# A change to a kernel

A Trainium2 kernel in raw Bass. Each change is traced through the code before it is run; then its result is given, and at the end why.

## The inputs

From the reference program:

~~~python
D_MODEL = 1024
BATCH = 1
SEQ = 256
DEPTH = 1
PLE_DIM = 256
D_FF = 2816
FFN_RES_WEIGHT = 0.5
NORM_EPS = 1e-6
Q_BLOCK = 128
MLA_HEADS = 8
MLA_NOPE = 64
MLA_ROPE = 32
MLA_QK = MLA_NOPE + MLA_ROPE
MLA_V = 64
Q_LORA = 384
KV_LORA = 256
ROPE_BASE = 10000.0
SB_HEADS = 8
SB_HEAD_DIM = 64
SB_WIDTH = SB_HEADS * SB_HEAD_DIM
MLA_WIDTH = MLA_HEADS * MLA_V
COL_CQ = Q_LORA
COL_CKV = KV_LORA
COL_KROPE = MLA_ROPE
COL_SB = 3 * SB_WIDTH
COL_GATES = 2 * D_MODEL
IN_COLS = COL_CQ + COL_CKV + COL_KROPE + COL_SB + COL_GATES
SPLITS = list(np.cumsum([COL_CQ, COL_CKV, COL_KROPE, COL_SB])[:])
DEPTH_2 = 2
N_A_LAYERS = DEPTH_2 // 2
N_B_LAYERS = DEPTH_2 - N_A_LAYERS
N_HEADS = 16
HEAD_DIM = 64
N_KV_GROUPS = 4
HEADS_PER_GROUP = N_HEADS // N_KV_GROUPS
D_FF_2 = 4 * D_MODEL
CONV_WIDTH = 3
CMP_BLOCK = 32
CMP_STRIDE = 16
SEL_BLOCK = 64
SEL_TOP_N = 16
WINDOW = 512
PHI_HIDDEN = 256
N_BUCKETS = 32
MAX_DISTANCE = 128
EPS = 1e-6
NEG_INF = -1e30
FORCED_SCORE = 1e9
def setup_inputs(seed=0):
    out = dict(first_inputs(seed))
    for name, value in second_inputs(seed + 1).items():
        if name != "x":
            out[name + "_2"] = value
    return out
def setup_inputs(seed=0):
    import zlib
    import numpy as np
    out = dict(_drawn_inputs(seed))
    spreads = {}
    factors = {'ffn1_norm': 5.319,
     'mix_norm': 4.787,
     'q_latent_norm': 8.0,
     'kv_latent_norm': 8.0,
     'q_head_norm': 8.0,
     'k_head_norm': 8.0,
     'ffn2_norm': 16.116,
     'ple_norm': 200.0,
     'kv_norm_2': 10.466,
     'cmp_pe_k_2': 200.0,
     'cmp_pe_v_2': 155.781,
     'rel_bias_2': 9.742,
     'norm_mix_2': 3.404,
     'norm_mlp_2': 8.0,
     'p': 5.334,
     'w_ple_gate': 7.445,
     'w_ple_proj': 5.198}
    for name, (base, spread) in spreads.items():
        noise = np.random.default_rng([zlib.crc32(name.encode()), seed]).standard_normal(out[name].shape)
        drawn = base * np.exp(spread * noise) if base else spread * noise
        out[name] = __import__('jax').numpy.asarray(drawn.astype(out[name].dtype))
    for name, factor in factors.items():
        out[name] = (out[name] * factor).astype(out[name].dtype)
    return out
~~~

## The kernel

This version passes the check below. Parts that the changes do not touch are left out, as marked.

~~~python
from contextlib import ExitStack
import numpy as np
import concourse.bass as bass
from concourse import mybir
F32 = mybir.dt.float32
F32R = mybir.dt.float32r
BF16 = mybir.dt.bfloat16
I32 = mybir.dt.int32
ALU = mybir.AluOpType
ACT = mybir.ActivationFunctionType
AX = mybir.AxisListType
P = 128
S = 256
D = 1024
KT = D // P
# ... lines 16 to 19 left out
RING = 3
CH = 2048
HEADS, NOPE, ROPE = 8, 64, 32
QK = NOPE + ROPE
# ... lines 24 to 36 stand in the diff
    C[_name] = _at
# ... lines 38 to 43 stand in the diff
           ("blk_v", 1), ("o_nsa", 4), ("mlp1", 4)]
PC, NP, _at = {}, {}, 0
for _name, _n in _pieces:
    PC[_name], NP[_name] = _at, _n
    _at += _n
_small = [("ffn1", 8), ("mix", 8), ("c_q", 3), ("c_kv", 2), ("ffn2", 8), ("ple", 8), ("mix0", 8),
          ("mlp0", 8), ("kv", 8), ("mix1", 8), ("mlp1", 8), ("final", 8), ("conv_w", 24),
# ... lines 51 to 58 left out
CN, _at = {}, 0
for _name, _n in _const:
    CN[_name] = _at
    _at += _n
N_CONST = _at
ACC, TURN, SUMS = 0, 4, 7
# ... lines 65 to 85 left out
class Steps:
    def __init__(self, eng, sem):
        self.eng, self.sem, self.n = eng, sem, 0
    def inc(self, ins):
        ins.then_inc(self.sem, 1)
        self.n = self.n + 1
    def wait(self):
        self.eng.wait_ge(self.sem, self.n)
    def done(self, ins):
        self.inc(ins)
        self.wait()
def program(nc, x_t, p_t, positions, weights, small, consts, rel_bias, bias_rows, bias_skew, out):
    with ExitStack() as ctx:
        def sb(name, shape, dt=F32):
            return ctx.enter_context(nc.sbuf_tensor(name, shape, dt))
        def sem(name):
            return ctx.enter_context(nc.semaphore(name))
        bank = ctx.enter_context(nc.psum_tensor("bank", [P, 8, 512], F32))
        raw = sb("raw", [P, RING, CH])
# ... lines 105 to 111 stand in the diff
        x_f, y_f = sb("x_f", [P, KT, S]), sb("y_f", [P, KT, S])
        y_hl = sb("y_hl", [P, KT, 2, S], F32R)
        hidden = nc.alloc_sbuf_tensor_at("hidden", [P, 2 * MF, 2, S], F32R, offset=over)
        second = sb("second", [P, 2, 2, S])
        x_h, x_l = x_hl[:, :, 0, :], x_hl[:, :, 1, :]
        y_h, y_l = y_hl[:, :, 0, :], y_hl[:, :, 1, :]
        sq = sb("sq", [P, KT, S])
        hid_f = sb("hid_f", [P, 2, S])
        t_exp, t_a, t_b, r_sb = sb("t_exp", [P, S]), sb("t_a", [P, S]), sb("t_b", [P, S]), sb("r_sb", [P, S])
        t_ab = sb("t_ab", [P, 2, S])
        r_lat = sb("r_lat", [P, 2, S])
        r_tok = sb("r_tok", [P, 2, 2])
        t_m = sb("t_m", [P, S])
        sv = sb("sv", [P, 2, 512])
        mv = sb("mv", [P, 2, 512])
        par = sb("par", [P, N_SMALL])
        con = sb("con", [P, N_CONST])
        ones = sb("ones", [P, P])
        zeros = sb("zeros", [P, 512], BF16)
        relb = sb("relb", [33, 16])
# ... lines 132 to 138 stand in the diff
        x_in, small_in, con_in, relb_in, pos_in, p_in = (
            sem("x_in"), sem("small_in"), sem("con_in"), sem("relb_in"), sem("pos_in"), sem("p_in"))
        setup = sem("setup")
        sq_ready, ss_ready, ms_ready, r0_ready = sem("sq_ready"), sem("ss_ready"), sem("ms_ready"), sem("r0_ready")
        op_hi, op_lo = sem("op_hi"), sem("op_lo")
        second_out, sig_in = sem("second_out"), sem("sig_in")
        ffn_sig, hid_full, hid_hi, hid_lo = sem("ffn_sig"), sem("hid_full"), sem("hid_hi"), sem("hid_lo")
        acc_ready, h_upd, drained = sem("acc_ready"), sem("h_upd"), sem("drained")
        dve_step, act_step = sem("dve_step"), sem("act_step")
        ab_ready, sum_ready, r_ready, rt_mm, conv_full = (
            sem("ab_ready"), sem("sum_ready"), sem("r_ready"), sem("rt_mm"), sem("conv_full"))
        rope_ang, rope_sin = sem("rope_ang"), sem("rope_sin")
        sv_done, qk_raw, ss_head = sem("sv_done"), sem("qk_raw"), sem("ss_head")
        rq_mm, rq_done = sem("rq_mm"), sem("rq_done")
        r_head, bc_ready, normed, rot_ready, rope_cos, roped = (
            sem("r_head"), sem("bc_ready"), sem("normed"), sem("rot_ready"), sem("rope_cos"), sem("roped"))
        m_scores, m_max, m_exp, m_prob, m_pt, m_ptc, m_pv = (
            sem("m_scores"), sem("m_max"), sem("m_exp"), sem("m_prob"), sem("m_pt"), sem("m_ptc"), sem("m_pv"))
        s_z, s_abs, s_min, s_ln, s_l, s_e, s_x, s_a, s_pv = (
            sem("s_z"), sem("s_abs"), sem("s_min"), sem("s_ln"), sem("s_l"), sem("s_e"), sem("s_x"), sem("s_a"),
            sem("s_pv"))
        merged_done = sem("merged_done")
        ple_sig = sem("ple_sig")
        bias_ready, bias_out, bias_in = sem("bias_ready"), sem("bias_out"), sem("bias_in")
        bias_mm = sem("bias_mm")
        gates_done, ple_raw, g_raw = sem("gates_done"), sem("ple_raw"), sem("g_raw")
        kv_done, blk_ready = sem("kv_done"), sem("blk_ready")
# ... lines 166 to 171 stand in the diff
            sem("n_scores"), sem("n_max"), sem("n_exp"), sem("n_prob"), sem("n_pt"), sem("n_ptc"), sem("n_ptd"),
            sem("n_pv"))
        y_ready, stored = sem("y_ready"), sem("stored")
        def col(name, i=0, n=1):
# ... lines 176 to 178 left out
        ident = cst("ident", P)
        flat = lambda t: t[:, :, :].rearrange("p a b -> p (a b)")
        x_flat, sq_flat, y_flat = flat(x_f), flat(sq), flat(y_f)
        x_hlf = x_hl[:, :, :, :].rearrange("p a b c -> p (a b c)")
        x_hf, x_lf = x_hlf[:, 0:KT * S], x_hlf[:, KT * S:2 * KT * S]
        two = lambda ap: ap.rearrange("p (a b) -> p a b", a=2)
        r_two = r_sb[:, :].rearrange("p (a b) -> p a b", a=1).to_broadcast([P, 2, S])
        m_p = [x_flat[:, 384 * i:384 * i + 384] for i in range(2)]
        m_t = [x_flat[:, 768 + 384 * i:1152 + 384 * i] for i in range(2)]
        s_t1 = x_flat[:, 1536:1920]
        s_t2, s_m, s_lm = (sq_flat[:, 384 * i:384 * i + 384] for i in range(3))
        s_p = [sq_flat[:, 1152 + 384 * i:1536 + 384 * i] for i in range(2)]
        v_cmp = mv[:, 0, 0:64]
        c_stat = mv[:, 1, 160:288].rearrange("p (a q h) -> p a q h", a=4, q=2)
        k_cmp = mv[:, 1, 0:64].rearrange("p (j e n) -> p j e n", j=2, e=2)
# ... lines 194 to 202 stand in the diff
        cos_part = (v_pad[64:96, :, 0:S], t_ab[64:96, :, :])
        z_bank = (1, 3)
        sb_q, sb_k = y_f[:, 0:4, :], y_f[:, 4:8, :]
        gate = gate_or_bias
        lat_raw = heads[:, 0:5, :]
# ... lines 208 to 214 stand in the diff
        block = ctx.enter_context(nc.Block())
        @block.sync
        def _(sp):
            sp.dma_start(h[:, :, :], x_t).then_inc(x_in, 16)
            sp.dma_start(par[:, :], small).then_inc(small_in, 16)
            for c in range(RING):
                sp.dma_start(raw[:, c, :], weights[c]).then_inc(raw_landed[c], 16)
            sp.dma_start(con[:, :], consts).then_inc(con_in, 16)
            sp.dma_start(relb[0:32, :], rel_bias).then_inc(relb_in, 16)
            sp.dma_start(pos_i[64:96, :], positions.partition_broadcast(32)).then_inc(pos_in, 16)
            with sp.Fori(1, N_CHUNKS // RING) as i:
                for j in range(RING):
                    sp.wait_ge(lo_split, RING * i + (j - RING + 1))
# ... lines 228 to 233 left out
        def _(pool):
# ... lines 235 to 240 left out
            def low(stage):
                b = HID[stage]
                for j in range(UPS[stage]):
                    pool.wait_ge(hid_hi, b + j + 1)
                    if stage in ("ffn1", "ffn2"):
                        at, src = slice(j, j + 1), hid_f[:, 0:1, :]
                    else:
                        at, src = slice(2 * j, 2 * j + 2), hid_f[:, :, :]
# ... lines 249 to 269 left out
            pool.dma_start(heads[:, 0:2, :], p_t).then_inc(p_in, 16)
            pool.wait_ge(p_in, 16)
            low("ffn2")
            low("mlp0")
            pool.wait_ge(chunk_used, C["mlp0"] + 2 * MF)
            toeplitz = bass.AP(tensor=bias_skew, offset=P - 1, ap=[[LINE, P], [P * SKEW, G_HEADS], [1, S]])
            pool.dma_start(gate_or_bias[:, :, :], toeplitz).then_inc(bias_in, 16)
# ... lines 277 to 282 stand in the diff
            st = Steps(act, act_step)
            def split(c, s, turn):
                act.wait_ge(raw_landed[s], 16 * turn)
                nc.scalar.activation(w_hi[:, s, :], raw[:, s, :], ACT.Copy).then_inc(hi_split, 1)
            def nxt(c):
                if c + RING < N_CHUNKS:
                    act.wait_ge(chunk_used, c + 1)
                    split(c + RING, c % RING, (c + RING) // RING + 1)
# ... lines 291 to 297 left out
            def hi(dst, src, full_sem=None, full_value=None, free=None):
                if full_sem is not None:
                    act.wait_ge(full_sem, full_value)
                if free is not None:
                    act.wait_ge(chunk_used, free)
                nc.scalar.activation(dst, src, ACT.Copy).then_inc(op_hi, 1)
# ... lines 304 to 428 left out
            def m_front(hd):
                act.wait_ge(m_max, hd + 1)
                for q in range(2):
                    c = slice(0, 128) if q == 0 else slice(128, 384)
                    o = 4 * (hd % 2) + q
                    nc.scalar.activation(m_p[hd % 2][:, c], m_p[hd % 2][:, c], ACT.Exp, scale=q_scale[:, q, hd:hd + 1],
                                         bias=stat[:, 8 + o:9 + o], accum_out=stat[:, 16 + o:17 + o]).then_inc(m_exp, 1)
# ... lines 436 to 501 left out
            c = C["kv_raw"]
            nxt(c)
            for j in range(4):
# ... lines 505 to 551 stand in the diff
            downs("mlp1", "final", None)
        @block.vector
        def _(dve):
            st = Steps(dve, dve_step)
            V = nc.vector
            def split(s, count):
                dve.wait_ge(hi_split, count)
                V.tensor_tensor(w_lo[:, s, :], raw[:, s, :], w_hi[:, s, :].bitcast(F32), ALU.subtract).then_inc(lo_split, 1)
            def nxt(c):
                if c + RING < N_CHUNKS:
                    split(c % RING, c + RING + 1)
# ... lines 563 to 572 left out
            def rsqrt(name, ss, rows=slice(0, P), width=D, r_out=None, last=None):
# ... lines 574 to 579 left out
                ins = V.scalar_tensor_tensor(out=r_out, in0=t_a[rows, :], scalar=1.5, in1=t_exp[rows, :],
# ... lines 581 to 585 left out
            def gained_lo(dst, src, hi_part, name, a, b):
                made[0] += 1
                dve.wait_ge(op_hi, made[0])
                for t in range(a, b):
                    ins = V.scalar_tensor_tensor(out=dst[:, t - a, :], in0=src[:, t - a, :], scalar=col(name, t),
# ... lines 591 to 912 left out
            def conv_turn(i):
                st.n = i * 8 + n
                for j in range(2):
# ... lines 916 to 920 left out
                    for k in range(3):
                        tap = 2 - k
                        w = par[:, bass.ds(i * 2 + (SM["conv_w"] + 8 * tap + j), 1)]
                        src = v_pad[:, j, tap:tap + S]
# ... lines 925 to 954 left out
            for w in range(2):
# ... lines 956 to 961 left out
                for half in range(2):
                    for e in range(2):
                        rows = slice(64 * half, 64 * half + 64)
                        src = t_ab[64 * e:64 * e + 64, :, :].rearrange("p a (n l) -> p l a n", l=16)
                        dst = y_flat[rows, 960 * w:960 * w + 960].rearrange("p (l g n) -> p l g n", l=16, g=4)
                        for t in range(2):
                            ins = V.tensor_tensor(dst[:, :, 2 * t + e, :], src[:, :, t, half:half + NCMP],
# ... lines 969 to 974 left out
            for w in range(2):
                dve.wait_ge(chunk_used, C["k_att"] + w + 1)
                V.tensor_tensor((n_ks, n_kw)[w], two(bank[:, (6, 0)[w], :]), r_two, ALU.mult).then_inc(kv_done, 1)
                nxt(C["k_att"] + w)
            dve.wait_ge(rt_mm, 2)
            st.done(V.tensor_copy(r_tok[:, 0, :], bank[:, SUMS, 0:256:128]))
            for w in range(2):
                dve.wait_ge(chunk_used, C["v_att"] + w + 1)
                for t in range(2):
                    V.tensor_scalar((n_vs, n_vw)[w][:, t, :], bank[:, (1, 2)[w], t * 256:t * 256 + 256],
                                    r_tok[:, 0, t:t + 1], None, ALU.mult).then_inc(kv_done, 1)
# ... lines 986 to 999 stand in the diff
            dve.wait_ge(g_sig, 1)
# ... lines 1001 to 1073 stand in the diff
                        st.done(V.tensor_reduce(by_head(c_sum[:, q, :]), c, AX.X, ALU.add))
                    st.done(V.reciprocal(c_rec, c_sum))
                    for q in range(2):
                        g0 = nsa_g[:, q, 0:48:3].rearrange("p (g t) -> p t g", g=4)
                        st.done(V.tensor_tensor(by_head(c_fac[:, q, :]), by_head(c_rec[:, q, :]), g0, ALU.mult))
# ... lines 1079 to 1086 stand in the diff
            factor("mlp1")
            st.done(V.tensor_tensor(t_b[:, :], r_sb[:, :], r_sb[:, :], ALU.mult))
            ups("mlp1")
            downs("mlp1", 1.0, "final", None, None)
            factor("final")
            for t in range(KT):
                ins = V.scalar_tensor_tensor(out=x_f[:, t, :], in0=h[:, t, :], scalar=col("final", t),
# ... lines 1094 to 1097 left out
        def _(pe):
            mm = nc.tensor.matmul
# ... lines 1100 to 1103 left out
            def wide(out_, s, c, m, x, start, stop):
                kw = dict(skip_group_check=True)
# ... lines 1106 to 1109 left out
            def pair(s, bk, x, pieces=None):
                if pieces is None:
                    for t in range(2):
                        for k in range(KT):
                            last = product(bank[:, bk, t * S:(t + 1) * S], s, k * 256 + t * P, P, x[:, k, :, :],
                                           k == 0, k == KT - 1)
                    return last
                n = NP[pieces]
                for p in range(n):
                    pe.wait_ge(op_lo, PC[pieces] + p + 1)
                    for t in range(2):
                        for k in range(KT // n * p, KT // n * (p + 1)):
                            last = product(bank[:, bk, t * S:(t + 1) * S], s, k * 256 + t * P, P, x[:, k, :, :],
                                           k == 0 and t == 0, k == KT - 1, skip_group_check=True)
                return last
# ... lines 1125 to 1144 left out
            def tokens(s, bk, width, kts, x, base, first, last_):
                for t in range(2):
                    for n, k in enumerate(kts):
                        tok = slice(t * P, t * P + P)
                        c = base + n * width if isinstance(base, int) else base[n]
                        o = bk(t)
                        a, b = x[:, k, 0, tok], x[:, k, 1, tok]
                        wh, wl = w_hi[:, s, c:c + width], w_lo[:, s, c:c + width]
                        kw = dict(skip_group_check=True)
                        mm(o, a, wh, start=first and n == 0, stop=False, **kw)
                        mm(o, a, wl, start=False, stop=False, **kw)
                        ins = mm(o, b, wh, start=False, stop=last_ and n == len(kts) - 1, **kw)
                return ins
# ... lines 1158 to 1291 left out
            for hd in range(HEADS + 1):
# ... lines 1293 to 1308 left out
                if hd >= 1:
# ... lines 1310 to 1323 left out
                    cols = slice(g * 64, g * 64 + 64)
# ... lines 1325 to 1336 left out
            for half in range(2):
                for w in range(2):
# ... lines 1339 to 1341 left out
                    for o in range(4):
                        dst = bank[:, 4 * half + 2 * w + o // 2, (o % 2) * S:(o % 2) * S + S]
# ... lines 1344 to 1368 left out
            with pe.Fori(1, 4) as i:
                for j in range(3):
                    arrived(i * 3 + (c + j + 1))
                    pe.wait_ge(drained, i * 3 + (DRAIN["conv"] + j - 2))
                    pair((c + j) % RING, TURN + j, x_hl).then_inc(chunk_used, 1)
# ... lines 1374 to 1379 left out
            pair(c % RING, TURN + 1, x_hl).then_inc(chunk_used, 1)
            project("k_att", [6, 0], x_hl, None)
            transposed_factors(2, r_sb)
            for w in range(2):
                c = C["v_att"] + w
# ... lines 1385 to 1498 stand in the diff
NSA_ORDER = [(2 * (t // 4) + e) * 4 + t % 4 for t in range(8) for e in range(2)]
def make_constants():
    c = np.zeros((P, N_CONST), np.float32)
    def put(name, a, row=0):
        c[row:row + a.shape[0], CN[name]:CN[name] + a.shape[1]] = a
# ... lines 1504 to 1528 left out
def pack_weights(w):
# ... lines 1530 to 1535 left out
    def rows(a, kt=None):
        return a.reshape(-1, P, a.shape[1]).transpose(1, 0, 2)
    def pairs(a):
        for n in range(0, a.shape[1], 256):
            add(rows(a[:, n:n + 256]))
# ... lines 1541 to 1563 left out
    for half in range(2):
# ... lines 1565 to 1574 left out
    for i in range(4):
        for a, b in ((tile(1, 2 * i), tile(2, 2 * i)), (tile(1, 2 * i + 1), tile(2, 2 * i + 1)),
                     (tile(0, 2 * i), tile(0, 2 * i + 1))):
            add(rows(np.concatenate([a, b], 1)))
    pairs(w["a_w_out_2"][0])
    mlp(w["mlp_w1_2"][0], w["mlp_w2_2"][0])
# ... lines 1581 to 1590 stand in the diff
    assert out.shape == (N_CHUNKS, P, CH), out.shape
    return out
def pack_small(w):
    s = np.zeros((P, N_SMALL), np.float32)
    s_cols = lambda v: v.reshape(-1, P).T
# ... lines 1596 to 1609 left out
def kernel(**inputs):
# ... lines 1611 to 1613 left out
    tok = lambda a: np.ascontiguousarray(a.T.reshape(-1, P, S).transpose(1, 0, 2))
# ... lines 1615 to 1633 left out
~~~

## The check

Each version is built for the chip and then run in the instruction-level simulator with its race detector on. The run must end, and the outputs must be finite and agree with the reference within bounds. A version can fail by a data race, a semaphore race, a deadlock, NaN or inf, wrong values, a read of memory that it has not written, or a refusal by the build. The simulator fills memory that was never written with NaN and refuses most reads of bytes that still belong to an earlier tile.

## Change 1, to the kernel above

~~~diff
--- before.py
+++ after.py
@@ -24,13 +24,14 @@
 NCMP = S // 16 - 1
 NVALID0 = 7
 G_HEADS = 16
+PAIRS = G_HEADS // 2
 LINE = 384
 SKEW = LINE + 1
 UPDATES = 4
 _sizes = [("ffn1", FF + FF // 2), ("latent", 3), ("sb_q", 2), ("sb_k", 2), ("sb_v", 2), ("q_up", 2),
           ("kv_up", 1), ("gates", 8), ("branch", 4), ("w_out", 4), ("ffn2", FF + FF // 2),
           ("ple_gate0", 1), ("ple_proj", 1), ("ple_gate", 3), ("conv_in", 12), ("conv_out", 4), ("mlp0", 2 * MF),
-          ("kv_raw", 2), ("k_att", 2), ("v_att", 2), ("nsa_q", 4), ("nsa_gate", 1), ("phi", 4),
+          ("kv_raw", 2), ("k_att", 2), ("v_att", 2), ("nsa_q0", 1), ("nsa_gate", 1), ("phi", 4), ("nsa_q", 3),
           ("nsa_out", 4), ("mlp1", 2 * MF)]
 C, _at = {}, 0
 for _name, _n in _sizes:
@@ -38,6 +39,9 @@
     _at += _n
 N_CHUNKS = _at
 assert N_CHUNKS % RING == 0
+NSA_Q = [C["nsa_q0"]] + [C["nsa_q"] + j for j in range(3)]
+NSA_Q_BANK = (6, 7, 6, 0)
+PHI_BANK = (5, 0)
 PLE_GATE = [C["ple_gate0"]] + [C["ple_gate"] + j for j in range(3)]
 _pieces = [("ffn1", 4), ("mix", 8), ("c_q", 2), ("c_kv", 1), ("o", 4), ("merged", 4), ("ffn2", 4), ("p", 1),
            ("ple", 8), ("mix0", 4), ("conv", 4), ("mlp0", 4), ("kv", 8), ("mix1", 4), ("blk_k", 1),
@@ -105,7 +109,10 @@
         w_hl = sb("w_hl", [P, RING, 2, CH], F32R)
         w_hi, w_lo = w_hl[:, :, 0, :], w_hl[:, :, 1, :]
         h = sb("h", [P, KT, S])
+        x_at = nc.sbuf_base
         x_hl = sb("x_hl", [P, KT, 2, S], F32R)
+        nsa_t = nc.alloc_sbuf_tensor_at("nsa_t", [P, 2, 2, 768], F32, offset=x_at)
+        nsa_p = nc.alloc_sbuf_tensor_at("nsa_p", [P, 4, S], F32, offset=x_at + 2 * 2 * 768 * 4)
         over = nc.sbuf_base
         gate_or_bias = sb("gate_or_bias", [P, 16, S])
         heads = sb("heads", [P, 16, S])
@@ -132,7 +139,7 @@
         bias_1d = sb("bias_1d", [16, 384])
         pos_i, rope_tab = sb("pos_i", [P, S], I32), sb("rope_tab", [P, 2, S])
         v_pad = sb("v_pad", [P, 2, S + 2])
-        stat = sb("stat", [P, 64])
+        stat = sb("stat", [P, 96])
         raw_landed = [sem(f"raw_landed{i}") for i in range(RING)]
         hi_split, lo_split, chunk_used = sem("hi_split"), sem("lo_split"), sem("chunk_used")
         first_hi, first_lo = sem("first_hi"), sem("first_lo")
@@ -166,6 +173,7 @@
         phi_t = sem("phi_t")
         phi_sig, phi_hid, phi_mm, cmp_done = sem("phi_sig"), sem("phi_hid"), sem("phi_mm"), sem("cmp_done")
         q_done, g_sig = sem("q_done"), sem("g_sig")
+        n_rec, n_near, n_ptx = sem("n_rec"), sem("n_near"), sem("n_ptx")
         c_scores, c_sub, c_exp, c_prob, c_pt, c_ptc = (
             sem("c_scores"), sem("c_sub"), sem("c_exp"), sem("c_prob"), sem("c_pt"), sem("c_ptc"))
         n_scores, n_max, n_exp, n_prob, n_pt, n_ptc, n_ptd, n_pv = (
@@ -194,9 +202,9 @@
         nsa_g = mv[:, 1, 64:160].rearrange("p (a b) -> p a b", a=2)
         cmp_hid = sv[:, 0, 0:240].rearrange("p (w k n) -> p w k n", w=2, k=2)
         phi_h = sv[0:60, 1, :].rearrange("p (w n) -> p w n", w=2)
-        n_pa = [x_flat[:, 512 * i:512 * i + 512] for i in range(3)]
-        n_pb = [x_flat[:, 1536 + 256 * i:1792 + 256 * i] for i in range(2)] + [t_ab[:, 0, :]]
-        n_t = [sq_flat[:, 768 * i:768 * i + 768] for i in range(2)]
+        n_pa = [x_flat[:, 512 * i:512 * i + 512] for i in range(4)] + [
+            second[:, i, :, :].rearrange("p a b -> p (a b)") for i in range(2)]
+        n_pb = [t_ab[:, i, :] for i in range(2)] + [nsa_p[:, i, :] for i in range(4)]
         c_p = y_flat[:, 0:1024].rearrange("p (q t g n) -> p q t g n", q=2, t=4, g=4)
         c_t = y_flat[:, 1024:2048]
         c_n = (NVALID0, NCMP)
@@ -208,7 +216,7 @@
         n_q, n_ks, n_kw, n_vs, n_vw = heads[:, 0:8, :], heads[:, 8:10, :], heads[:, 10:12, :], heads[:, 12:14, :], heads[:, 14:16, :]
         k_rope = t_b
         def n_parts(k):
-            pa, pb = n_pa[k % 3], n_pb[k % 3]
+            pa, pb = n_pa[k % 6], n_pb[k % 6]
             return pa[:, 0:256], pa[:, 256:512], pb[:, 0:128], pb[:, 128:256]
         pair_bank = (1, 2, 3, 4, 5, 0, 1, 2)
         q_scale, q_minus = (stat[:, 32 + 16 * i:48 + 16 * i].rearrange("p (t h) -> p t h", t=2) for i in range(2))
@@ -277,6 +285,14 @@
             pool.wait_ge(bias_in, 16)
             pool.wait_ge(op_lo, PC["blk_v"] + 1)
             nc.gpsimd.memset(y_flat[:, 0:1024], 0.0).then_inc(setup, 1)
+            for k in range(G_HEADS):
+                o = 16 * (k % 6)
+                pool.wait_ge(n_rec, k + 1)
+                for m, ap in enumerate(n_parts(k)):
+                    at = 3 * NSA_ORDER[k] + 1 + m % 2
+                    ins = nc.gpsimd.tensor_scalar(ap, ap, stat[:, o + 12 + m:o + 13 + m],
+                                                  nsa_g[:, 1 - m // 2, at:at + 1], ALU.mult, ALU.mult)
+                ins.then_inc(n_prob, 1)
             low("mlp1")
         @block.scalar
         def _(act):
@@ -505,47 +521,61 @@
                 gained_hi(y_h[:, 2 * j:2 * j + 2, :], h[:, 2 * j:2 * j + 2, :], "mix1", 2 * j, 2 * j + 2)
             for j in range(1, 6):
                 nxt(c + j)
-            hi(x_hf[:, 0:960], y_flat[:, 0:960], blk_ready, 4, C["nsa_q"])
+            hi(x_hf[:, 0:960], y_flat[:, 0:960], blk_ready, 4, C["nsa_q0"])
             hi(x_hf[:, 960:1920], y_flat[:, 960:1920], blk_ready, 8)
-            for j in range(4):
-                nxt(C["nsa_q"] + j)
+            nxt(C["nsa_q0"])
             act.wait_ge(g_raw, 1)
             nc.scalar.activation(nsa_g[:, :, :], nsa_g[:, :, :], ACT.Sigmoid).then_inc(g_sig, 1)
             nxt(C["nsa_gate"])
-            for w in range(2):
-                nxt(C["phi"] + w)
-            for w in range(2):
+            nxt(C["phi"])
+            def phi_gate(w):
                 act.wait_ge(chunk_used, C["phi"] + 2 * w + 2)
                 if w == 1:
                     act.wait_ge(phi_hid, 1)
-                nc.scalar.activation(t_exp[0:60, :], bank[0:60, (7, 3)[w], 0:256], ACT.Sigmoid).then_inc(phi_sig, 1)
+                nc.scalar.activation(t_exp[0:60, :], bank[0:60, PHI_BANK[w], 0:256], ACT.Sigmoid).then_inc(phi_sig, 1)
+            phi_gate(0)
+            nxt(C["phi"] + 1)
+            nxt(C["phi"] + 2)
+            phi_gate(1)
             nc.scalar.preload_act_table_set("natural_log_exp_and_others")
-            for k in range(G_HEADS + 2):
-                if k == 3:
+            nxt(C["phi"] + 3)
+            def n_exps(k):
+                act.wait_ge(n_max, k + 1)
+                o = 16 * (k % 6)
+                for m, ap in enumerate(n_parts(k)):
+                    nc.scalar.activation(ap, ap, ACT.Exp, bias=stat[:, o + 4 + m:o + 5 + m],
+                                         accum_out=stat[:, o + 8 + m:o + 9 + m]).then_inc(n_exp, 1)
+            def n_copies(t, e):
+                act.wait_ge(n_pt, 2 * t + e + 1)
+                if t >= 2:
+                    act.wait_ge(n_pv, t - 1)
+                if e == 0:
+                    nc.scalar.activation(nsa_t[:, t % 2, 0, 0:512], bank[:, 5, :], ACT.Copy).then_inc(n_ptc, 1)
+                elif t % 2 == 0:
+                    nc.scalar.activation(nsa_t[:, t % 2, :, 512:768], two(bank[:, 7, :]), ACT.Copy).then_inc(n_ptx, 1)
+            n_exps(0)
+            n_exps(1)
+            nxt(NSA_Q[1])
+            n_exps(2)
+            n_exps(3)
+            nxt(NSA_Q[2])
+            for q in range(2):
+                c = c_p[:, q, :, :, 0:c_n[q]]
+                act.wait_ge(c_sub, q + 1)
+                nc.scalar.activation(c, c, ACT.Exp).then_inc(c_exp, 1)
+            for t in range(2, PAIRS + 2):
+                for e in range(2):
+                    if t < PAIRS:
+                        n_exps(2 * t + e)
+                    n_copies(t - 2, e)
+                if t == 3:
                     act.wait_ge(c_pt, 1)
                     nc.scalar.activation(c_t[:, 512:1024], bank[:, 1, :], ACT.Copy).then_inc(c_ptc, 1)
-                if k >= 2:
-                    act.wait_ge(n_pt, 2 * k - 3)
-                    if k >= 4:
-                        act.wait_ge(n_pv, k - 3)
-                    nc.scalar.activation(n_t[k % 2][:, 0:512], bank[:, 6, :], ACT.Copy).then_inc(n_ptc, 1)
-                if k < G_HEADS:
-                    act.wait_ge(n_max, k + 1)
-                    o = 16 * (k % 3)
-                    for m, ap in enumerate(n_parts(k)):
-                        nc.scalar.activation(ap, ap, ACT.Exp, bias=stat[:, o + 4 + m:o + 5 + m],
-                                             accum_out=stat[:, o + 8 + m:o + 9 + m]).then_inc(n_exp, 1)
-                if k in (1, 2):
-                    nxt(C["phi"] + k + 1)
-                if k == 1:
-                    for q in range(2):
-                        c = c_p[:, q, :, :, 0:c_n[q]]
-                        act.wait_ge(c_sub, q + 1)
-                        nc.scalar.activation(c, c, ACT.Exp).then_inc(c_exp, 1)
-                if k % 4 == 3 and k >= 7:
-                    m = k // 4 - 1
-                    hi(y_h[:, 2 * m:2 * m + 2, :], two(bank[:, m % 2, :]), n_pv, 4 * m + 4)
-            hi(y_h[:, 6:8, :], two(bank[:, 1, :]), n_pv, G_HEADS)
+                    nxt(NSA_Q[3])
+                if t in (5, 7, 9):
+                    m = (t - 5) // 2
+                    hi(y_h[:, 2 * m:2 * m + 2, :], two(bank[:, m % 2, :]), n_pv, 2 * m + 2)
+            hi(y_h[:, 6:8, :], two(bank[:, 1, :]), n_pv, PAIRS)
             w = C["nsa_out"]
             norm("mlp1", x_h, w, (w, w + 1, w + 2), w + 3)
             ups("mlp1")
@@ -986,14 +1016,15 @@
                 nxt(C["v_att"] + w)
             lo(x_lf[:, 0:960], y_flat[:, 0:960], x_hf[:, 0:960])
             lo(x_lf[:, 960:1920], y_flat[:, 960:1920], x_hf[:, 960:1920])
-            for j in range(4):
-                dve.wait_ge(chunk_used, C["nsa_q"] + j + 1)
-                V.scalar_tensor_tensor(out=n_q[:, 2 * j:2 * j + 2, :], in0=two(bank[:, TURN + j % 3, :]), scalar=0.125,
-                                       in1=r_two, op0=ALU.mult, op1=ALU.mult).then_inc(q_done, 1)
-                nxt(C["nsa_q"] + j)
+            def query(j):
+                dve.wait_ge(chunk_used, NSA_Q[j] + 1)
+                V.scalar_tensor_tensor(out=n_q[:, 2 * j:2 * j + 2, :], in0=two(bank[:, NSA_Q_BANK[j], :]),
+                                       scalar=0.125, in1=r_two, op0=ALU.mult, op1=ALU.mult).then_inc(q_done, 1)
+            query(0)
+            nxt(NSA_Q[0])
             dve.wait_ge(chunk_used, C["nsa_gate"] + 1)
             for t in range(2):
-                ins = V.tensor_scalar(nsa_g[:, t, :], bank[:, SUMS, t * 48:t * 48 + 48], r_tok[:, 0, t:t + 1], None,
+                ins = V.tensor_scalar(nsa_g[:, t, :], bank[:, 7, t * 48:t * 48 + 48], r_tok[:, 0, t:t + 1], None,
                                       ALU.mult)
             ins.then_inc(g_raw, 1)
             nxt(C["nsa_gate"])
@@ -1001,73 +1032,91 @@
             g0 = nsa_g[:, 0, 0:48:3]
             st.done(V.tensor_scalar(g0, g0, cst("has_any", 1), None, ALU.mult))
             V.memset(mv[:, 1, 0:64], 0.0)
-            for w in range(2):
-                nxt(C["phi"] + w)
-            for w in range(2):
+            nxt(C["phi"])
+            def phi_silu(w):
                 dve.wait_ge(phi_sig, w + 1)
-                V.tensor_tensor(phi_h[:, w, :], bank[0:60, (7, 3)[w], 0:256], t_exp[0:60, :],
+                V.tensor_tensor(phi_h[:, w, :], bank[0:60, PHI_BANK[w], 0:256], t_exp[0:60, :],
                                 ALU.mult).then_inc(phi_hid, 1)
+            phi_silu(0)
+            nxt(C["phi"] + 1)
+            nxt(C["phi"] + 2)
+            phi_silu(1)
+            dve.wait_ge(bias_in, 16)
+            def n_tops(k):
+                t, e, o = k // 2, k % 2, 16 * (k % 6)
+                bias = gate_or_bias[:, NSA_ORDER[k], :]
+                dve.wait_ge(n_scores, k + 1)
+                if t >= 3:
+                    dve.wait_ge(n_pt, 2 * (t - 2))
+                a, b = bank[:, 2 + e, :], bank[:, 4, 256 * e:256 * e + 256]
+                for m, (dst, src) in enumerate(zip(n_parts(k), (a[:, 0:256], a[:, 256:512], b[:, 0:128],
+                                                                b[:, 128:256]))):
+                    if m == 2:
+                        dve.wait_ge(n_scores, 2 * t + 2)
+                    st.inc(V.tensor_tensor_reduce(dst, src, bias if m < 2 else bias[:, 128:256], 1.0, -3e38,
+                                                  ALU.add, ALU.max, stat[:, o + m:o + m + 1]))
+                st.wait()
+                V.tensor_scalar(stat[:, o + 4:o + 8], stat[:, o:o + 4], -1.0, None, ALU.mult).then_inc(n_max, 1)
+            def n_recs(k):
+                o = 16 * (k % 6)
+                dve.wait_ge(n_exp, 4 * k + 4)
+                V.reciprocal(stat[:, o + 12:o + 16], stat[:, o + 8:o + 12]).then_inc(n_rec, 1)
+            def n_copies(t):
+                dve.wait_ge(n_pt, 2 * t + 2)
+                if t >= 2:
+                    dve.wait_ge(n_pv, t - 1)
+                V.tensor_copy(nsa_t[:, t % 2, 1, 0:512], bank[:, 6, :]).then_inc(n_ptd, 1)
+                if t % 2 == 1:
+                    V.tensor_copy(nsa_t[:, t % 2, :, 512:768], two(bank[:, 7, :])).then_inc(n_ptx, 1)
+            n_tops(0)
+            n_tops(1)
+            nxt(C["phi"] + 3)
+            n_recs(0)
+            query(1)
             dve.wait_ge(phi_t, 1)
-            V.tensor_copy(sv[:, 0, 0:240], bank[:, 0, 0:240]).then_inc(phi_hid, 1)
+            V.tensor_copy(sv[:, 0, 0:240], bank[:, 1, 0:240]).then_inc(phi_hid, 1)
+            n_recs(1)
+            nxt(NSA_Q[1])
             dve.wait_ge(phi_mm, 1)
             for e in range(2):
                 rows = slice(64 * e, 64 * e + 64)
-                src = bank[rows, 1, 0:32].rearrange("p (a b) -> p a b", a=2)
+                src = bank[rows, 1, 256:288].rearrange("p (a b) -> p a b", a=2)
                 ins = V.tensor_copy(k_cmp[rows, :, e, 0:NCMP], src[:, :, 0:NCMP])
             ins.then_inc(cmp_done, 1)
             for g in range(4):
                 rows = slice(32 * g, 32 * g + NCMP)
-                ins = V.tensor_copy(v_cmp[rows, :], bank[rows, 1, 64:128])
+                ins = V.tensor_copy(v_cmp[rows, :], bank[rows, 1, 320:384])
             ins.then_inc(cmp_done, 1)
-            dve.wait_ge(bias_in, 16)
+            query(2)
+            n_tops(2)
+            n_tops(3)
+            n_recs(2)
+            nxt(NSA_Q[2])
+            n_recs(3)
+            query(3)
             c_max, c_sum, c_rec, c_fac = (c_stat[:, m, :, :] for m in range(4))
             by_head = lambda ap: ap.rearrange("p (t g) -> p t g", t=4)
-            for k in range(G_HEADS + 2):
-                if k < G_HEADS:
-                    o = 16 * (k % 3)
-                    bias = gate_or_bias[:, NSA_ORDER[k], :]
-                    dve.wait_ge(n_scores, k + 1)
-                    if k >= 3:
-                        dve.wait_ge(n_pt, 2 * (k - 2))
-                    a, b = bank[:, 4 - 2 * (k % 2), :], bank[:, 5 - 2 * (k % 2), :]
-                    for m, (dst, src) in enumerate(zip(n_parts(k), (a[:, 0:256], a[:, 256:512], b[:, 0:128],
-                                                                    b[:, 128:256]))):
-                        st.inc(V.tensor_tensor_reduce(dst, src, bias if m < 2 else bias[:, 128:256], 1.0, -3e38,
-                                                      ALU.add, ALU.max, stat[:, o + m:o + m + 1]))
-                    st.wait()
-                    V.tensor_scalar(stat[:, o + 4:o + 8], stat[:, o:o + 4], -1.0, None, ALU.mult).then_inc(n_max, 1)
-                if k == 3:
-                    dve.wait_ge(c_pt, 1)
-                    V.tensor_copy(c_t[:, 0:512], bank[:, 0, :]).then_inc(c_ptc, 1)
-                if k >= 2:
-                    dve.wait_ge(n_pt, 2 * k - 2)
-                    if k >= 4:
-                        dve.wait_ge(n_pv, k - 3)
-                    V.tensor_copy(n_t[k % 2][:, 512:768], bank[:, 7, 0:256]).then_inc(n_ptd, 1)
-                if 1 <= k <= G_HEADS:
-                    g, o = k - 1, 16 * ((k - 1) % 3)
-                    dve.wait_ge(n_exp, 4 * k)
-                    st.done(V.reciprocal(stat[:, o + 12:o + 16], stat[:, o + 8:o + 12]))
-                    for m, ap in enumerate(n_parts(g)):
-                        at = 3 * NSA_ORDER[g] + 1 + m % 2
-                        ins = V.tensor_scalar(ap, ap, stat[:, o + 12 + m:o + 13 + m],
-                                              nsa_g[:, 1 - m // 2, at:at + 1], ALU.mult, ALU.mult)
-                    ins.then_inc(n_prob, 1)
-                if k in (1, 2):
-                    nxt(C["phi"] + k + 1)
-                if k == 1:
-                    dve.wait_ge(c_scores, 1)
-                    dve.wait_ge(setup, 6)
-                    for q in range(2):
-                        c = c_p[:, q, :, :, 0:c_n[q]]
-                        first = (159, 31)[q]
-                        bs = gate_or_bias[:, :, first:256:16].rearrange("p (g t) n -> p t g n", g=4)
-                        src = bank[:, q, :].rearrange("p (t g n) -> p t g n", t=4, g=4)[:, :, :, 0:c_n[q]]
-                        st.done(V.tensor_tensor(c, src, bs, ALU.add))
-                        st.done(V.tensor_reduce(by_head(c_max[:, q, :]), c, AX.X, ALU.max))
-                        mx = c_max[:, q, :].rearrange("p (t g n) -> p t g n", t=4, n=1).to_broadcast([P, 4, 4, c_n[q]])
-                        V.tensor_tensor(c, c, mx, ALU.subtract).then_inc(c_sub, 1)
-                if k == 2:
+            dve.wait_ge(c_scores, 1)
+            dve.wait_ge(setup, 6)
+            for q in range(2):
+                c = c_p[:, q, :, :, 0:c_n[q]]
+                first = (159, 31)[q]
+                bs = gate_or_bias[:, :, first:256:16].rearrange("p (g t) n -> p t g n", g=4)
+                src = bank[:, q, :].rearrange("p (t g n) -> p t g n", t=4, g=4)[:, :, :, 0:c_n[q]]
+                st.done(V.tensor_tensor(c, src, bs, ALU.add))
+                st.done(V.tensor_reduce(by_head(c_max[:, q, :]), c, AX.X, ALU.max))
+                mx = c_max[:, q, :].rearrange("p (t g n) -> p t g n", t=4, n=1).to_broadcast([P, 4, 4, c_n[q]])
+                V.tensor_tensor(c, c, mx, ALU.subtract).then_inc(c_sub, 1)
+            for t in range(2, PAIRS + 2):
+                if t < PAIRS:
+                    n_tops(2 * t)
+                    n_tops(2 * t + 1)
+                if t < PAIRS:
+                    n_recs(2 * t)
+                n_copies(t - 2)
+                if t < PAIRS:
+                    n_recs(2 * t + 1)
+                if t == 2:
                     dve.wait_ge(c_exp, 2)
                     for q in range(2):
                         c = c_p[:, q, :, :, 0:c_n[q]]
@@ -1079,8 +1128,12 @@
                         c = c_p[:, q, :, :, 0:c_n[q]]
                         fac = c_fac[:, q, :].rearrange("p (t g n) -> p t g n", t=4, n=1).to_broadcast([P, 4, 4, c_n[q]])
                         V.tensor_tensor(c, c, fac, ALU.mult).then_inc(c_prob, 1)
-                if k % 4 == 3 and k >= 7:
-                    m = k // 4 - 1
+                if t == 3:
+                    dve.wait_ge(c_pt, 1)
+                    V.tensor_copy(c_t[:, 0:512], bank[:, 0, :]).then_inc(c_ptc, 1)
+                    nxt(NSA_Q[3])
+                if t in (5, 7, 9):
+                    m = (t - 5) // 2
                     lo(y_l[:, 2 * m:2 * m + 2, :], two(bank[:, m % 2, :]), y_h[:, 2 * m:2 * m + 2, :])
             lo(y_l[:, 6:8, :], two(bank[:, 1, :]), y_h[:, 6:8, :])
             project_out("nsa_out", "mlp1", x_h, x_l)
@@ -1385,114 +1438,136 @@
                 arrived(c + 1)
                 tokens(c % RING, lambda t: bank[:, 1 + w, t * 256:t * 256 + 256], 256, range(KT), x_hl, 0, True,
                        True).then_inc(chunk_used, 1)
-            for j in range(4):
-                c = C["nsa_q"] + j
+            T = nc.tensor.transpose
+            kw = dict(skip_group_check=True)
+            def query(j):
+                c = NSA_Q[j]
                 arrived(c + 1)
-                if j == 0:
-                    pe.wait_ge(blk_ready, 8)
-                if j == 2:
-                    pe.wait_ge(kv_done, 3)
-                if j == 3:
-                    pe.wait_ge(q_done, 1)
-                pair(c % RING, TURN + j % 3, y_hl, "mix1" if j == 0 else None).then_inc(chunk_used, 1)
+                pair(c % RING, NSA_Q_BANK[j], y_hl, "mix1" if j == 0 else None).then_inc(chunk_used, 1)
+            def n_score(t):
+                if t >= 1:
+                    pe.wait_ge(n_max, 2 * t)
+                j = t // 4
+                def piece(e, o, tok, keys):
+                    r = slice(64 * e, 64 * e + 64)
+                    return mm(o, n_q[r, t, tok], heads[r, keys[0], keys[1]], start=True, stop=True, **kw)
+                q0, q1 = slice(0, 128), slice(128, 256)
+                sel, win = (8 + j, slice(0, 256)), (10 + j, slice(0, 256))
+                near = (slice(8 + j, 12, 2), slice(0, 128))
+                piece(0, bank[:, 4, 0:256], q0, near).then_inc(n_near, 1)
+                piece(1, bank[:, 3, 0:256], q1, sel)
+                piece(0, bank[:, 2, 0:256], q1, sel)
+                piece(1, bank[:, 3, 256:512], q1, win)
+                piece(0, bank[:, 2, 256:512], q1, win).then_inc(n_scores, 1)
+                pe.wait_ge(n_near, t + 1)
+                piece(1, bank[:, 4, 256:512], q0, near).then_inc(n_scores, 1)
+            def n_turn(t):
+                for e in range(2):
+                    (s1, w1, s0, w0) = n_parts(2 * t + e)
+                    pe.wait_ge(n_prob, 2 * t + e + 1)
+                    if t >= 1:
+                        pe.wait_ge((n_ptc, n_ptd)[e], t)
+                        pe.wait_ge(n_ptx, t)
+                    a, b = bank[:, 5 + e, :], bank[:, 7, 256 * e:256 * e + 256]
+                    T(a[:, 0:128], s0, ident)
+                    T(a[:, 128:256], s1[:, 0:128], ident)
+                    T(a[:, 256:384], w0, ident)
+                    T(a[:, 384:512], w1[:, 0:128], ident)
+                    T(b[:, 0:128], s1[:, 128:256], ident)
+                    T(b[:, 128:256], w1[:, 128:256], ident).then_inc(n_pt, 1)
+            def n_out(t):
+                pe.wait_ge(n_ptc, t + 1)
+                pe.wait_ge(n_ptd, t + 1)
+                pe.wait_ge(n_ptx, t + 1)
+                if t >= 4 and t % 2 == 0:
+                    pe.wait_ge(op_lo, PC["o_nsa"] + t // 2 - 1)
+                for part in range(5):
+                    for e in range(2):
+                        grp = 2 * (t // 4) + e
+                        cols, own = slice(64 * grp, 64 * grp + 64), slice(32 * grp, 32 * grp + NCMP)
+                        nt = nsa_t[:, t % 2, e, :]
+                        o = bank[64 * e:64 * e + 64, t // 2 % 2, (t % 2) * S:(t % 2) * S + S]
+                        if part == 0:
+                            mm(o, n_vs[:, 0, cols], nt[:, 0:256], start=True, stop=False, **kw)
+                        elif part == 1:
+                            mm(o, n_vw[:, 0, cols], nt[:, 256:512], start=False, stop=False, **kw)
+                        elif part == 2:
+                            mm(o, v_cmp[own, :], c_t[own, (t % 4) * S:(t % 4) * S + S], start=False, stop=False, **kw)
+                        elif part == 3:
+                            mm(o[:, 128:256], n_vs[:, 1, cols], nt[:, 512:640], start=False, stop=False, **kw)
+                        else:
+                            ins = mm(o[:, 128:256], n_vw[:, 1, cols], nt[:, 640:768], start=False, stop=True, **kw)
+                ins.then_inc(n_pv, 1)
+            pe.wait_ge(kv_done, 3)
+            query(0)
+            pe.wait_ge(kv_done, 5)
             arrived(C["nsa_gate"] + 1)
-            tokens(C["nsa_gate"] % RING, lambda t: bank[:, SUMS, t * 48:t * 48 + 48], 48, range(KT), y_hl, 0,
+            tokens(C["nsa_gate"] % RING, lambda t: bank[:, 7, t * 48:t * 48 + 48], 48, range(KT), y_hl, 0,
                    True, True).then_inc(chunk_used, 1)
             pe.wait_ge(op_lo, PC["blk_v"] + 1)
-            pe.wait_ge(g_raw, 1)
+            pe.wait_ge(kv_done, 8)
             for w in range(2):
                 for half in range(2):
                     c = C["phi"] + 2 * w + half
                     arrived(c + 1)
                     for l in range(8):
-                        a, o = 960 * w + (8 * half + l) * 60, bank[0:120, (7, 3)[w], 0:256]
+                        a, o = 960 * w + (8 * half + l) * 60, bank[0:120, PHI_BANK[w], 0:256]
                         wh, wl = (t[:, c % RING, l * 256:l * 256 + 256] for t in (w_hi, w_lo))
                         mm(o, x_hf[:, a:a + 120], wh, start=half == 0 and l == 0, stop=False)
                         mm(o, x_hf[:, a:a + 120], wl, start=False, stop=False)
                         last = mm(o, x_lf[:, a:a + 120], wh, start=False, stop=half == 1 and l == 7)
                     last.then_inc(chunk_used, 1)
-            pe.wait_ge(kv_done, 8)
-            pe.wait_ge(q_done, 4)
-            T = nc.tensor.transpose
-            def n_score(k):
-                if k >= 2:
-                    pe.wait_ge(n_max, k - 1)
-                t, e = k // 2, k % 2
-                r, j = slice(64 * e, 64 * e + 64), t // 4
-                keys = heads[r, 8 + j:12:2, :]
-                mm(bank[:, 4 - 2 * e, :], n_q[r, t, 128:256], keys, start=True, stop=True)
-                mm(bank[:, 5 - 2 * e, 0:256], n_q[r, t, 0:128], keys[:, :, 0:128], start=True,
-                   stop=True).then_inc(n_scores, 1)
+            pe.wait_ge(q_done, 1)
+            n_score(0)
+            pe.wait_ge(g_raw, 1)
+            query(1)
             for w in range(2):
                 pe.wait_ge(phi_hid, w + 1)
                 for k in range(2):
                     at = 120 * w + 60 * k
-                    ins = T(bank[:, 0, at:at + 60], phi_h[:, w, P * k:P * k + P], con[0:60, CN["ident"]:CN["ident"] + 60])
+                    ins = T(bank[:, 1, at:at + 60], phi_h[:, w, P * k:P * k + P], con[0:60, CN["ident"]:CN["ident"] + 60])
             ins.then_inc(phi_t, 1)
+            query(2)
             pe.wait_ge(phi_hid, 3)
-            kw = dict(skip_group_check=True)
             for g in range(4):
                 e = g % 2
                 for k in range(2):
-                    mm(bank[64 * e:64 * e + 64, 1, (g // 2) * 16:(g // 2) * 16 + NCMP],
+                    at = 256 + (g // 2) * 16
+                    mm(bank[64 * e:64 * e + 64, 1, at:at + NCMP],
                        col("phi_k2", k * 64, 64), cmp_hid[:, 0, k, g * NCMP:(g + 1) * NCMP],
                        start=k == 0, stop=k == 1, **kw)
             for g in range(4):
                 for k in range(2):
-                    ins = mm(bank[32 * g:32 * g + NCMP, 1, 64:128], cmp_hid[:, 1, k, g * NCMP:(g + 1) * NCMP],
+                    ins = mm(bank[32 * g:32 * g + NCMP, 1, 320:384], cmp_hid[:, 1, k, g * NCMP:(g + 1) * NCMP],
                              col("phi_v2", k * 64, 64), start=k == 0, stop=k == 1, **kw)
             ins.then_inc(phi_mm, 1)
-            b6, b7 = bank[:, 6, :], bank[:, 7, :]
-            for k in range(G_HEADS + 3):
-                if k < G_HEADS:
-                    n_score(k)
-                if k == 1:
-                    pe.wait_ge(cmp_done, 2)
-                    for t in range(KT):
-                        at = (t % 4) * 128 + (t // 4) * 64
-                        for q in range(2):
-                            o = bank[:, q, at:at + 64].rearrange("p (e n) -> p e n", e=2)[:, :, 0:c_n[q]]
-                            ins = mm(o, n_q[:, t, P * q:P * q + P], k_cmp[:, t // 4, :, 0:c_n[q]], start=True,
-                                     stop=True)
-                    ins.then_inc(c_scores, 1)
-                if k == 3:
+            n_score(1)
+            query(3)
+            pe.wait_ge(q_done, 4)
+            pe.wait_ge(cmp_done, 2)
+            for t in range(KT):
+                at = (t % 4) * 128 + (t // 4) * 64
+                for q in range(2):
+                    o = bank[:, q, at:at + 64].rearrange("p (e n) -> p e n", e=2)[:, :, 0:c_n[q]]
+                    ins = mm(o, n_q[:, t, P * q:P * q + P], k_cmp[:, t // 4, :, 0:c_n[q]], start=True, stop=True)
+            ins.then_inc(c_scores, 1)
+            for t in range(2, PAIRS + 3):
+                if t < PAIRS:
+                    n_score(t)
+                if t - 2 < PAIRS:
+                    n_turn(t - 2)
+                if t == 3:
                     for q in range(2):
                         pe.wait_ge(c_prob, q + 1)
-                        for t in range(4):
-                            at = (t % 2) * S + q * P
-                            ins = T(bank[:, t // 2, at:at + P],
-                                    y_flat[:, 512 * q + 128 * t:512 * q + 128 * t + 128], ident)
+                        for i in range(4):
+                            at = (i % 2) * S + q * P
+                            ins = T(bank[:, i // 2, at:at + P],
+                                    y_flat[:, 512 * q + 128 * i:512 * q + 128 * i + 128], ident)
                     ins.then_inc(c_pt, 1)
-                if 2 <= k <= G_HEADS + 1:
-                    (s1, w1, s0, w0) = n_parts(k - 2)
-                    pe.wait_ge(n_prob, k - 1)
-                    if k >= 3:
-                        pe.wait_ge(n_ptc, k - 2)
-                        pe.wait_ge(n_ptd, k - 2)
-                    T(b6[:, 0:128], s0, ident)
-                    T(b6[:, 128:256], s1[:, 0:128], ident)
-                    T(b6[:, 256:384], w0, ident)
-                    T(b6[:, 384:512], w1[:, 0:128], ident).then_inc(n_pt, 1)
-                    T(b7[:, 0:128], s1[:, 128:256], ident)
-                    T(b7[:, 128:256], w1[:, 128:256], ident).then_inc(n_pt, 1)
-                if k == 3:
                     pe.wait_ge(c_ptc, 2)
-                if k >= 3:
-                    g = k - 3
-                    nt = n_t[g % 2]
-                    t, e = g // 2, g % 2
-                    grp = 2 * (t // 4) + e
-                    cols, own = slice(64 * grp, 64 * grp + 64), slice(32 * grp, 32 * grp + NCMP)
-                    o = bank[64 * e:64 * e + 64, t // 2 % 2, (t % 2) * S:(t % 2) * S + S]
-                    pe.wait_ge(n_ptc, g + 1)
-                    if g >= 8 and g % 4 == 0:
-                        pe.wait_ge(op_lo, PC["o_nsa"] + g // 4 - 1)
-                    mm(o, n_vs[:, 0, cols], nt[:, 0:256], start=True, stop=False)
-                    mm(o, n_vw[:, 0, cols], nt[:, 256:512], start=False, stop=False)
-                    mm(o, v_cmp[own, :], c_t[own, (t % 4) * S:(t % 4) * S + S], start=False, stop=False)
-                    pe.wait_ge(n_ptd, g + 1)
-                    mm(o[:, 128:256], n_vs[:, 1, cols], nt[:, 512:640], start=False, stop=False)
-                    mm(o[:, 128:256], n_vw[:, 1, cols], nt[:, 640:768], start=False, stop=True).then_inc(n_pv, 1)
+                if t >= 3:
+                    n_out(t - 3)
+            pe.wait_ge(op_lo, PC["o_nsa"] + 3)
             project("nsa_out", range(4), y_hl, "o_nsa")
             feed_forward("mlp1", x_hl, 10)
             sum_squares(11)
@@ -1581,10 +1656,12 @@
     for k in (0, 1, 2, 4, 3, 5):
         add(rows(w["w_kv_2"][:, 256 * k:256 * k + 256]))
     qg = w["b_w_qg_2"][0]
-    pairs(qg[:, :D].reshape(D, 16, 64)[:, NSA_ORDER].reshape(D, D))
+    q = qg[:, :D].reshape(D, 16, 64)[:, NSA_ORDER].reshape(D, D)
+    pairs(q[:, 0:256])
     add(rows(qg[:, D:]))
     for name in ("phi_k_w1_2", "phi_v_w1_2"):
         add(w[name].reshape(2, 16, 64, 256).transpose(0, 2, 1, 3).reshape(P, 16 * 256))
+    pairs(q[:, 256:])
     pairs(w["b_w_o_2"][0].reshape(16, 64, D)[NSA_ORDER].reshape(D, D))
     mlp(w["mlp_w1_2"][1], w["mlp_w2_2"][1])
     out = np.stack(chunks)
~~~

### Trace

1. Hunks in order.
- Constants: `PAIRS = 8`; `nsa_q` splits into `nsa_q0` (before `nsa_gate`) and three chunks after `phi`; `NSA_Q_BANK = (6, 7, 6, 0)`, `PHI_BANK = (5, 0)`.
- SBUF: `nsa_t` (12288 B) and `nsa_p` (4096 B) are placed on `x_hl` (16384 B); `stat` gets 96 columns; new `n_rec`, `n_near`, `n_ptx`.
- `n_pa`, `n_pb`: six slots on `x_flat`, `second`, `t_ab`, `nsa_p`.
- GpSimd scales the probabilities (`n_rec` in, `n_prob` out).
- ScalarE: `phi_gate`, `n_exps`, `n_copies` (banks 5, 7), moved `nxt`.
- VectorE: `query`, `n_tops` (banks 2, 3, 4), `n_recs`, `n_copies` (banks 6, 7); phi results in bank 1.
- TensorE: `query`, `n_score`, `n_turn`, `n_out` per pair; entry waits changed.
- `pack_weights` follows the new chunk order.

2. Can the ring stall? With b = `C["nsa_q0"]`: gate b+1, phi b+2..b+5, `NSA_Q[1..3]` b+6..b+8. Both engines call `nxt` on b..b+8 in rising order. `query(1)` needs the split of b+6, `nxt(C["phi"] + 1)`, issued after `phi_gate(0)` and `phi_silu(0)`, which need only b+3 used. `query(3)` needs `nxt(C["phi"] + 3)`; on VectorE it follows `n_tops(1)`, which needs `n_score(0)` alone. VectorE's `n_tops(2)` needs `n_score(1)`, which waits `n_max >= 2`, already given. No cycle.

3. Entry banks. TensorE `query(0)` writes bank 6 after `kv_done >= 3`. The two `k_att` reads give 2 increments and the `v_att` reads 4, total 6, yet the passing code waits for 8; so two increments come earlier, from left-out lines, and 3 is the read of bank 6. The gate matmul into bank 7 waits `kv_done >= 5`, which follows the finished `st.done` copy of `r_tok` from `SUMS`. Phi writes banks 5 and 0 after `kv_done >= 8`. Bank 7 for `query(1)` waits `g_raw >= 1`. Bank 6 for `query(2)`: `q_done >= 1` was awaited before `n_score(0)`. Bank 0 for `query(3)`: `phi_hid >= 2` is `phi_silu(1)`, which follows ScalarE's read through `phi_sig`. The removed `pe.wait_ge(blk_ready, 8)` guarded bank 4, now first written after `op_lo >= PC["blk_v"] + 1`. These close.

4. Does `n_score(1)` read `n_q` before it is written? It reads `n_q[r, 1, tok]`, written by `query(0)` (tiles 0, 1). Pairs 2..7 follow `q_done >= 4`. Keys: `near` is `slice(8 + j, 12, 2)`, tiles 8, 10 or 9, 11, as before; `sel` and `win` land in the halves that `n_tops` maps to s1, w1.

5. Bank 4 takes two row tiles (e = 0, 1). The Trainium skill, PSUM — Partial Sum Buffer, says different row tiles must not write one bank at once. `pe.wait_ge(n_near, t + 1)` separates them. VectorE reads bank 4 only after `n_scores >= 2 * t + 2`. `n_tops(2t)` reads bank 2 at `n_scores >= 2t + 1`, when only the bank 4 piece remains. `n_score(t)` waits `n_max >= 2t`, after the reads of the previous pair.

6. The aliases on `x_hl`: who reads those bytes last? The phi matmuls read `x_hf`, `x_lf` up to element 3968. `nsa_p` (elements 3072..4095) serves slots 2..5, first written by `n_tops(2)` behind `n_scores >= 3`, issued after the phi matmuls, which complete in order. `nsa_t` is written behind `n_pt`. Each is written under its own name before being read. `n_tops(0)` writes `x_flat[0:512]` and `t_ab[:, 0]`; the last users of `x_f` and `second` are in left-out lines.

7. Slot reuse: `n_tops(6)` (t = 3, slot 0) waits `n_pt >= 2`, the transposes of k = 0, 1, which follow `n_prob`, `n_rec`, `n_exp`. For t = 7, `n_pt >= 10` covers k = 8, 9. The `stat` block o = 16(k % 6) is covered by the same chain; slots 2, 3 share columns 32..63 with `q_scale`, `q_minus`, used in the earlier stage. GpSimd touches only SBUF; both scalars are fp32.

8. Banks 5, 6, 7 in `n_turn`. `n_turn(0)` follows `q_done >= 4` and `phi_hid >= 3`. For t >= 1, e = 0 waits `n_ptc >= t`, `n_ptx >= t`; e = 1 waits `n_ptd >= t`. Can `n_ptx` be met by a different increment? Copy t needs `n_pt >= 2t + 2`, and `n_turn(t)` waited `n_ptx >= t`, so the increments form a chain: ScalarE 1, VectorE 2, ScalarE 3. Only one engine reads bank 7 per pair. ScalarE reads bank 5 at `n_pt >= 2t + 1` while e = 1 writes banks 6, 7. `nsa_t[t % 2]` is reused after `n_pv >= t - 1`.

9. Loop progress. TensorE at t = 3: `n_score(3)`, `n_turn(1)`, compressed transposes, `c_ptc >= 2`, `n_out(0)`. ScalarE's `n_copies(1, e)` needs `n_turn(1)` only; the `c_t` copies follow `c_pt`. `n_copies(2)` needs `n_pv >= 1` from `n_out(0)`, done at t = 3. `n_out(4)` at t = 7 waits piece 1 of `o_nsa`, made at t = 5 from `n_pv >= 2`. `n_out(6)` at t = 9 waits piece 2, made at t = 7 from `n_pv >= 4`. The last piece waits `n_pv >= 8`, from t = 10. `y_h[0:2]` is written well after `query(3)` read `y_hl`. No hang.

10. `n_out` now interleaves e inside each part. For t = 0 both outputs are in bank 0, columns 0:256, partitions 0..63 and 64..127. The two `start=True` matmuls clear bits in different quadrants, so accumulation holds. Part 2 is different: `own` is partitions 0..14 for e = 0 and 32..46 for e = 1, so the two `v_cmp[own, :]` matmuls are issued back to back from row tiles 0 and 32 into bank 0, with no wait between them. Before the change full-row matmuls of the same head surrounded each one. The Trainium skill, TensorE: Matmul & The Clock Gate, says matmuls on distinct row groups run concurrently. Is this a conflict? The vendor rule quoted for row tiles names the bank; the measured collision concerns one bank and quadrant, and these two outputs lie in quadrants 0-1 and 2-3. Each also follows a 128-row matmul into its own quadrants, as in the earlier sequence. By the bank × quadrant rule it closes on `bank[64 * e:64 * e + 64, ...]`; by the whole-bank reading it does not.

11. Banks 0, 1 elsewhere. Bank 1: transposes wait `kv_done >= 8` upstream; the phi matmuls wait `phi_hid >= 3`; compressed scores wait `cmp_done >= 2` and `q_done >= 4` (bank 0 read by `query(3)`). `project("nsa_out", range(4), ...)` follows `op_lo >= PC["o_nsa"] + 3`; its handling of bank 1 is left out. `y_flat[0:1024]` is zeroed under `setup >= 6`. SBUF grows by 128 B.

12. Weighing. Ring, semaphore counts, aliases and layouts close. The riskiest new access is the part 2 pair in `n_out`, two row tiles into one bank, separated only by the output quadrants `64 * e`. The forecast is a pass, with a bank conflict there as the likeliest failure.

Verdict before the run: it passes the check (chance of passing: 62 in 100).

### Result

The version passed the check.

## Why change 1 passed

A near version failed with a data race:

~~~text
PsumBankConflict: PSUM bank conflict (core 0): PE WRITE(bank) and the earlier PE WRITE(bank) both use PSUM bank 4, partitions 0-31, and nothing orders them: the earlier instruction is PE instruction #6041 and engine PE is only synchronized with PE instructions through #5966. PSUM collision: two Tensor Engine matmuls from different row tiles (stationary operands at SBUF partitions 0 and 64, tiling mode 64x128) write the same PSUM bank quadrant (partitions 0-127 and 0-127) without ordering. The PE array runs different row tiles of one tiling mode concurrently; on trn2 this is NRT error 1004 (PSUM_COLLISION) at 4 or more fp32 columns per matmul and silently wrong sums at 1-2 columns.
[cut]
~~~

From that version to this one (the hunks that bear on the fault; 7 others are left out):

~~~diff
--- before.py
+++ after.py
@@ -174,5 +174,5 @@
         phi_sig, phi_hid, phi_mm, cmp_done = sem("phi_sig"), sem("phi_hid"), sem("phi_mm"), sem("cmp_done")
         q_done, g_sig = sem("q_done"), sem("g_sig")
-        n_rec = sem("n_rec")
+        n_rec, n_near, n_ptx = sem("n_rec"), sem("n_near"), sem("n_ptx")
         c_scores, c_sub, c_exp, c_prob, c_pt, c_ptc = (
             sem("c_scores"), sem("c_sub"), sem("c_exp"), sem("c_prob"), sem("c_pt"), sem("c_ptc"))
@@ -1025,5 +1025,5 @@
             dve.wait_ge(chunk_used, C["nsa_gate"] + 1)
             for t in range(2):
-                ins = V.tensor_scalar(nsa_g[:, t, :], bank[:, 5, t * 48:t * 48 + 48], r_tok[:, 0, t:t + 1], None,
+                ins = V.tensor_scalar(nsa_g[:, t, :], bank[:, 7, t * 48:t * 48 + 48], r_tok[:, 0, t:t + 1], None,
                                       ALU.mult)
             ins.then_inc(g_raw, 1)
@@ -1052,4 +1052,6 @@
                 for m, (dst, src) in enumerate(zip(n_parts(k), (a[:, 0:256], a[:, 256:512], b[:, 0:128],
                                                                 b[:, 128:256]))):
+                    if m == 2:
+                        dve.wait_ge(n_scores, 2 * t + 2)
                     st.inc(V.tensor_tensor_reduce(dst, src, bias if m < 2 else bias[:, 128:256], 1.0, -3e38,
                                                   ALU.add, ALU.max, stat[:, o + m:o + m + 1]))
@@ -1455,9 +1455,10 @@
                 sel, win = (8 + j, slice(0, 256)), (10 + j, slice(0, 256))
                 near = (slice(8 + j, 12, 2), slice(0, 128))
+                piece(0, bank[:, 4, 0:256], q0, near).then_inc(n_near, 1)
+                piece(1, bank[:, 3, 0:256], q1, sel)
                 piece(0, bank[:, 2, 0:256], q1, sel)
-                piece(1, bank[:, 3, 0:256], q1, sel)
-                piece(0, bank[:, 4, 0:256], q0, near)
                 piece(1, bank[:, 3, 256:512], q1, win)
                 piece(0, bank[:, 2, 256:512], q1, win).then_inc(n_scores, 1)
+                pe.wait_ge(n_near, t + 1)
                 piece(1, bank[:, 4, 256:512], q0, near).then_inc(n_scores, 1)
             def n_turn(t):
~~~

The place most open to a break is bank 4 in `n_score`. Both heads of a pair write it from different row tiles: `r = slice(64 * e, 64 * e + 64)` puts the stationary `n_q` at partitions 0 and 64, and both outputs, `bank[:, 4, 0:256]` and `bank[:, 4, 256:512]`, cover partitions 0-127. The rule comes from the message and agrees with the Trainium skill, PSUM — Partial Sum Buffer: row tiles of one tiling mode run concurrently, so two of them must not write one bank quadrant unordered, even at disjoint columns.

The near version issued both pieces with only two other matmuls between them and no wait. Its message names bank 4, stationary partitions 0 and 64 and mode 64x128, which fits that pair. Here the e = 0 piece carries `.then_inc(n_near, 1)`, which fires on completion, and `pe.wait_ge(n_near, t + 1)` holds the e = 1 piece until then. Banks 2 and 3 each take one row tile. Before the change, each row tile `e` had banks of its own (`4 - 2 * e`, `5 - 2 * e`).

The added `dve.wait_ge(n_scores, 2 * t + 2)` keeps VectorE out of bank 4 while the last piece writes it; no version that lacks only that wait is shown.

The trace in hindsight. The step on bank 4 decided it: it named `pe.wait_ge(n_near, t + 1)` and the `2 * t + 2` wait. Step 6 has a false number: the phi matmuls read `x_lf[:, a:a + 120]` with `a` up to 1860, so they reach element 2048 + 1980 = 4028 of `x_hl`, not 3968, which is where the written part ends. Its conclusion stands, because `nsa_p` overlaps those reads either way and is first written after them. The last step ranked the `v_cmp[own, :]` pair in `n_out` as riskiest, while the near version failed at bank 4. The pass settles that doubt for the checker: outputs at partitions 0-63 and 64-127 of one bank raised no conflict, as the quadrant wording of the message implies. It settles nothing about the chip. Step 3 inferred two earlier `kv_done` increments from left-out lines. Steps 6, 7 and 11 rested on left-out lines for the last users of `x_f` and `second`, for the use of `q_minus`, and for `project`.

To carry over. When a change packs matmuls whose operands start at different SBUF partitions into one PSUM bank, list bank and output quadrants for each. Where two row tiles of one tiling mode share a bank quadrant, look for a completion increment on the first or on a later matmul, with a TensorE wait that covers it before the second, or for an explicit drain between them, because disjoint columns and issue order do not separate them.
